# Expert-loop synchronisation: seeding of the scatter semaphores, dropped cross-job waits and a moved one-hot block on the vector engine

A Trainium2 kernel in raw Bass, reviewed for correctness before it was run.

## The reference

~~~python
import math
import jax, jax.numpy as jnp
from jax import lax
import numpy as np
D_MODEL = 1024
BATCH = 1
SEQ = 256
DEPTH = 1
CHUNK = 64
HEAD_DIM = 64
ATTN_SCALE = HEAD_DIM ** -0.5
RMS_EPS = 1e-5
DIFF_HEADS = D_MODEL // (2 * HEAD_DIM)
DIFF_V_DIM = 2 * HEAD_DIM
DIFF_QK_WIDTH = DIFF_HEADS * 2 * HEAD_DIM
DIFF_V_WIDTH = DIFF_HEADS * DIFF_V_DIM
Q_BLOCK = 128
SWA_Q_HEADS = D_MODEL // HEAD_DIM
SWA_KV_HEADS = SWA_Q_HEADS // 8
SWA_GROUP = SWA_Q_HEADS // SWA_KV_HEADS
SWA_WINDOW = 128
SWA_WINDOW_CHUNKS = SWA_WINDOW // CHUNK
SWA_Q_WIDTH = SWA_Q_HEADS * HEAD_DIM
SWA_KV_WIDTH = SWA_KV_HEADS * HEAD_DIM
NUM_BUCKETS = 32
MAX_DISTANCE = 128
N_BIAS_HEADS = 2 * DIFF_HEADS + SWA_Q_HEADS
N_BRANCHES = 2
SPLIT_SIZES = (DIFF_QK_WIDTH, DIFF_QK_WIDTH, DIFF_V_WIDTH, SWA_Q_WIDTH, SWA_KV_WIDTH, SWA_KV_WIDTH, N_BRANCHES * D_MODEL)
IN_WIDTH = 3 * DIFF_QK_WIDTH + SWA_Q_WIDTH + 2 * SWA_KV_WIDTH + N_BRANCHES * D_MODEL
N_EXPERTS = 32
TOP_K = 4
D_EXPERT = D_MODEL
SWIGLU_ALPHA = 1.702
SWIGLU_LIMIT = 7.0
kernel_name = "hybrid_diffattn_swa_sinks_moe_block"
def rms_norm(x, g):
    xf = x.astype(jnp.float32)
    y = xf * lax.rsqrt(jnp.mean(xf * xf, axis=-1, keepdims=True) + RMS_EPS)
    return (y * g.astype(jnp.float32)).astype(x.dtype)
def t5_bucket(rel):
    nb = NUM_BUCKETS // 2
    max_exact = nb // 2
    ret = jnp.where(rel > 0, nb, 0).astype(jnp.int32)
    n = jnp.abs(rel)
    nf = jnp.maximum(n, 1).astype(jnp.float32)
    large = max_exact + (jnp.log(nf / max_exact) / math.log(MAX_DISTANCE / max_exact) * (nb - max_exact)).astype(jnp.int32)
    large = jnp.minimum(large, nb - 1)
    return ret + jnp.where(n < max_exact, n, large)
def diff_attention(q, k, v, lam, bias_table, subln_g, lambda_init):
    B, S, H = q.shape[0], q.shape[1], q.shape[2]
    nblk = S // Q_BLOCK
    qb = q.reshape(B, nblk, Q_BLOCK, H, 2, HEAD_DIM).transpose(1, 0, 2, 3, 4, 5)
    kpos = jnp.arange(S, dtype=jnp.int32)
    def one_block(args):
        q_blk, blk = args
        qpos = blk * Q_BLOCK + jnp.arange(Q_BLOCK, dtype=jnp.int32)
        rel = kpos[None, :] - qpos[:, None]
        bias = bias_table[t5_bucket(rel)].astype(jnp.float32)
        bias = bias.reshape(Q_BLOCK, S, H, 2).transpose(2, 3, 0, 1)
        allowed = (kpos[None, :] // CHUNK) <= (qpos[:, None] // CHUNK)
        s = jnp.einsum('bqhmd,bkhmd->bhmqk', q_blk, k).astype(jnp.float32) * ATTN_SCALE + bias
        s = jnp.where(allowed, s, -jnp.inf)
        p = jax.nn.softmax(s, axis=-1)
        p = p[:, :, 0] - lam * p[:, :, 1]
        return jnp.einsum('bhqk,bkhe->bqhe', p.astype(v.dtype), v)
    out = lax.map(one_block, (qb, jnp.arange(nblk, dtype=jnp.int32)))
    out = out.transpose(1, 0, 2, 3, 4).reshape(B, S, H, DIFF_V_DIM)
    out = rms_norm(out, subln_g) * (1.0 - lambda_init)
    return out.reshape(B, S, H * DIFF_V_DIM)
def shift_chunks(xc, w):
    if w == 0:
        return xc
    pad = [(0, 0), (w, 0)] + [(0, 0)] * (xc.ndim - 2)
    return jnp.pad(xc, pad)[:, :xc.shape[1]]
def swa_attention(q, k, v, sinks, bias_table):
    B, S = q.shape[0], q.shape[1]
    nC = S // CHUNK
    W = SWA_WINDOW_CHUNKS * CHUNK
    qc = q.reshape(B, nC, CHUNK, SWA_KV_HEADS, SWA_GROUP, HEAD_DIM)
    kc = k.reshape(B, nC, CHUNK, SWA_KV_HEADS, HEAD_DIM)
    vc = v.reshape(B, nC, CHUNK, SWA_KV_HEADS, HEAD_DIM)
    offsets = range(SWA_WINDOW_CHUNKS - 1, -1, -1)
    kw = jnp.concatenate([shift_chunks(kc, w) for w in offsets], axis=2)
    vw = jnp.concatenate([shift_chunks(vc, w) for w in offsets], axis=2)
    i = jnp.arange(CHUNK, dtype=jnp.int32)
    j = jnp.arange(W, dtype=jnp.int32)
    rel = j[None, :] - (SWA_WINDOW_CHUNKS - 1) * CHUNK - i[:, None]
    bias = bias_table[t5_bucket(rel)].astype(jnp.float32)
    bias = bias.transpose(2, 0, 1).reshape(SWA_KV_HEADS, SWA_GROUP, CHUNK, W)
    c = jnp.arange(nC, dtype=jnp.int32)
    valid = (c[:, None] - (SWA_WINDOW_CHUNKS - 1) + j[None, :] // CHUNK) >= 0
    valid = valid.reshape(1, nC, 1, 1, 1, W)
    s = jnp.einsum('bcqkgd,bcjkd->bckgqj', qc, kw).astype(jnp.float32) * ATTN_SCALE + bias
    s = jnp.where(valid, s, -jnp.inf)
    sink = jnp.broadcast_to(sinks.astype(jnp.float32).reshape(1, 1, SWA_KV_HEADS, SWA_GROUP, 1, 1), s.shape[:-1] + (1,))
    p = jax.nn.softmax(jnp.concatenate([s, sink], axis=-1), axis=-1)[..., :-1]
    o = jnp.einsum('bckgqj,bcjkd->bcqkgd', p.astype(v.dtype), vw)
    return o.reshape(B, S, SWA_Q_HEADS * HEAD_DIM)
def moe_ffn(h, router_w, router_b, w_gate_up, b_gate_up, w_down, b_down):
    B, S, D = h.shape
    t = h.reshape(B * S, D)
    logits = (t @ router_w + router_b).astype(jnp.float32)
    top_vals, top_idx = lax.top_k(logits, TOP_K)
    top_w = jax.nn.softmax(top_vals, axis=-1)
    combine = jnp.sum(jax.nn.one_hot(top_idx, N_EXPERTS, dtype=jnp.float32) * top_w[..., None], axis=1)
    out = jnp.zeros((B * S, D), jnp.float32)
    for e in range(N_EXPERTS):
        gu = t @ w_gate_up[e] + b_gate_up[e]
        gate = jnp.minimum(gu[:, ::2], SWIGLU_LIMIT)
        up = jnp.clip(gu[:, 1::2], -SWIGLU_LIMIT, SWIGLU_LIMIT)
        act = (up + 1.0) * gate * jax.nn.sigmoid(gate * SWIGLU_ALPHA)
        y = act @ w_down[e] + b_down[e]
        out = out + combine[:, e:e + 1] * y.astype(jnp.float32)
    return out.astype(h.dtype).reshape(B, S, D)
def setup_inputs(seed: int = 0) -> dict:
    key = jax.random.key(seed)
    ks = jax.random.split(key, 24)
    def nrm(k, shape, scale):
        return jax.random.normal(k, shape, jnp.float32) * scale
    def gain(k, shape):
        return 1.0 + nrm(k, shape, 0.02)
    L = DEPTH
    return {
        'x': nrm(ks[0], (BATCH, SEQ, D_MODEL), 1.0),
        'attn_norm_g': gain(ks[1], (L, D_MODEL)),
        'w_in': nrm(ks[2], (L, D_MODEL, IN_WIDTH), D_MODEL ** -0.5),
        'diff_q_norm_g': gain(ks[3], (L, HEAD_DIM)),
        'diff_k_norm_g': gain(ks[4], (L, HEAD_DIM)),
        'diff_lambda_q1': nrm(ks[5], (L, HEAD_DIM), 0.1),
        'diff_lambda_k1': nrm(ks[6], (L, HEAD_DIM), 0.1),
        'diff_lambda_q2': nrm(ks[7], (L, HEAD_DIM), 0.1),
        'diff_lambda_k2': nrm(ks[8], (L, HEAD_DIM), 0.1),
        'diff_subln_g': gain(ks[9], (L, DIFF_V_DIM)),
        'swa_q_norm_g': gain(ks[10], (L, HEAD_DIM)),
        'swa_k_norm_g': gain(ks[11], (L, HEAD_DIM)),
        'swa_sinks': nrm(ks[12], (L, SWA_Q_HEADS), 0.5),
        'rel_bias_table': nrm(ks[13], (NUM_BUCKETS, N_BIAS_HEADS), 0.1),
        'w_out': nrm(ks[14], (L, D_MODEL, D_MODEL), D_MODEL ** -0.5),
        'ffn_norm_g': gain(ks[15], (L, D_MODEL)),
        'router_w': nrm(ks[16], (L, D_MODEL, N_EXPERTS), D_MODEL ** -0.5),
        'router_b': nrm(ks[17], (L, N_EXPERTS), 0.01),
        'expert_w_gate_up': nrm(ks[18], (L, N_EXPERTS, D_MODEL, 2 * D_EXPERT), D_MODEL ** -0.5),
        'expert_b_gate_up': nrm(ks[19], (L, N_EXPERTS, 2 * D_EXPERT), 0.01),
        'expert_w_down': nrm(ks[20], (L, N_EXPERTS, D_EXPERT, D_MODEL), D_EXPERT ** -0.5),
        'expert_b_down': nrm(ks[21], (L, N_EXPERTS, D_MODEL), 0.01),
    }
def reference(x, attn_norm_g, w_in, diff_q_norm_g, diff_k_norm_g, diff_lambda_q1, diff_lambda_k1, diff_lambda_q2, diff_lambda_k2, diff_subln_g, swa_q_norm_g, swa_k_norm_g, swa_sinks, rel_bias_table, w_out, ffn_norm_g, router_w, router_b, expert_w_gate_up, expert_b_gate_up, expert_w_down, expert_b_down):
    B, S, _ = x.shape
    split_at = [int(o) for o in np.cumsum(SPLIT_SIZES)[:-1]]
    bias_a = rel_bias_table[:, :2 * DIFF_HEADS]
    bias_b = rel_bias_table[:, 2 * DIFF_HEADS:]
    for l in range(DEPTH):
        lambda_init = 0.8 - 0.6 * math.exp(-0.3 * l)
        h = rms_norm(x, attn_norm_g[l])
        proj = jnp.einsum('bsd,de->bse', h, w_in[l])
        qa, ka, va, qb, kb, vb, gate_pre = jnp.split(proj, split_at, axis=-1)
        qa = rms_norm(qa.reshape(B, S, DIFF_HEADS, 2, HEAD_DIM), diff_q_norm_g[l])
        ka = rms_norm(ka.reshape(B, S, DIFF_HEADS, 2, HEAD_DIM), diff_k_norm_g[l])
        va = va.reshape(B, S, DIFF_HEADS, DIFF_V_DIM)
        lam = (jnp.exp(jnp.sum(diff_lambda_q1[l].astype(jnp.float32) * diff_lambda_k1[l].astype(jnp.float32)))
               - jnp.exp(jnp.sum(diff_lambda_q2[l].astype(jnp.float32) * diff_lambda_k2[l].astype(jnp.float32)))
               + lambda_init)
        ya = diff_attention(qa, ka, va, lam, bias_a, diff_subln_g[l], lambda_init)
        qb = rms_norm(qb.reshape(B, S, SWA_Q_HEADS, HEAD_DIM), swa_q_norm_g[l])
        kb = rms_norm(kb.reshape(B, S, SWA_KV_HEADS, HEAD_DIM), swa_k_norm_g[l])
        yb = swa_attention(qb, kb, vb, swa_sinks[l], bias_b)
        g = jax.nn.sigmoid(gate_pre.astype(jnp.float32)).reshape(B, S, N_BRANCHES, D_MODEL).astype(x.dtype)
        mix = g[:, :, 0] * ya + g[:, :, 1] * yb
        x = x + jnp.einsum('bsd,de->bse', mix, w_out[l])
        x = x + moe_ffn(rms_norm(x, ffn_norm_g[l]), router_w[l], router_b[l], expert_w_gate_up[l], expert_b_gate_up[l], expert_w_down[l], expert_b_down[l])
    return x
_drawn_inputs = setup_inputs
def setup_inputs(seed=0):
    import zlib
    import numpy as np
    out = dict(_drawn_inputs(seed))
    spreads = {}
    factors = {'diff_lambda_q1': 31.392,
     'swa_q_norm_g': 2.846,
     'swa_k_norm_g': 6.193,
     'swa_sinks': 4.582,
     'expert_b_gate_up': 8.0,
     'expert_b_down': 8.0,
     'diff_k_norm_g': 3.424}
    for name, (base, spread) in spreads.items():
        noise = np.random.default_rng([zlib.crc32(name.encode()), seed]).standard_normal(out[name].shape)
        drawn = base * np.exp(spread * noise) if base else spread * noise
        out[name] = __import__('jax').numpy.asarray(drawn.astype(out[name].dtype))
    for name, factor in factors.items():
        out[name] = (out[name] * factor).astype(out[name].dtype)
    return out
~~~

## The kernel before

This version passed the check below.

Parts that the change does not touch are left out, as marked.

~~~python
import numpy as np
import concourse.bass as bass
from concourse import mybir
from contextlib import ExitStack
D = 1024
SEQ = 256
P = 128
TT = SEQ // P
KB = D // P
HD = 64
NH_DIFF = D // (2 * HD)
NH_SWA = D // HD
NBUCKET = 32
NE = 32
TOPK = 4
CH = 512
RING = 6
SLOTS = 64
PAIRS = NE // 2
TURNS = SEQ // SLOTS
EPS = 1e-5
LAMBDA_INIT = 0.2
LIMIT, ALPHA = 7.0, 1.702
MASKED = -1e30
IN_W = 3 * D + D + 4 * HD + 2 * D
N_IN = -(-IN_W // CH)
N_OUT = D // CH
FIRST_EXPERT_CHUNK = N_IN + N_OUT
GU_CHUNKS = 2 * D // CH
DN_CHUNKS = D // CH
JOB_CHUNKS = 2 * (GU_CHUNKS + DN_CHUNKS)
LINE = 384
N_GAINS = 2 * KB + 4
Q_A, K_A, V_A, Q_B, KV_B = 0, D // CH, 2 * D // CH, 3 * D // CH, 4 * D // CH
N_UNITS = N_IN * TT
NORMED = [c for c in range(N_IN) if c < V_A or Q_B <= c <= KV_B]
ITEMS = NH_DIFF + NH_SWA // 2
ITEM0_SLOT = 2 * Q_B
N_SLOTS = ITEM0_SLOT + ITEMS + 3
# ... lines 40 to 54 left out
def build(nc, x, attn_g, w_in, dq_g, dk_g, lq1, lk1, lq2, lk2, sub_g, sq_g, sk_g, sinks, table,
          w_out, ffn_g, router_w, router_b, w_gu, b_gu, w_dn, b_dn, one_hot, out):
    F, BF, I32, U32 = mybir.dt.float32, mybir.dt.bfloat16, mybir.dt.int32, mybir.dt.uint32
    ALU, ACT, AX = mybir.AluOpType, mybir.ActivationFunctionType, mybir.AxisListType
    ctx = ExitStack()
    with ctx:
        def sb(name, shape, dt=F):
            return ctx.enter_context(nc.sbuf_tensor(name, shape, dt))
        def sem(name):
            return ctx.enter_context(nc.semaphore(name))
        bias_line = nc.dram_tensor("bias_line", [NH_DIFF * 2 + NH_SWA, P, LINE], F, kind="Internal").ap()
# ... lines 66 to 139 left out
        wrec = sb("wrec", [P, TT])
        comb = e_flat[:, 256:256 + TT * TURNS * NE].rearrange("p (t a e) -> p t a e", t=TT, a=TURNS)
        n_key = TURNS * NE + 2
        key = e_flat[:, 1024:1024 + TT * n_key].rearrange("p (t k) -> p t k", t=TT)
        combT = pT_flat[0:NE, 0:SEQ]
        iota_e = sb("iota_e", [P, NE])
        iota_s = sb("iota_s", [P, SLOTS])
        cmax = sb("cmax", [1, 2])
        jobs_i = sb("jobs_i", [1, 1], I32)
        oneh = pT_flat[:, 256:256 + TT * 2 * SLOTS].rearrange("p (t s) -> p t s", t=TT)
        onew = pT_flat[:, 512:512 + TT * 2 * SLOTS].rearrange("p (t s) -> p t s", t=TT)
        onewT = pT_flat[:, 768:768 + SEQ]
        sel_base = sb("sel_base", [96, 2 * SLOTS])
        sel_pair = sb("sel_pair", [96, PAIRS + 1])
        sel = sb("sel", [96, 2 * SLOTS], BF)
        bank = [ctx.enter_context(nc.psum_tensor(f"bank{i}", [P, CH], F)) for i in range(8)]
        PROJ = bank[0:2]
        QT = bank[2]
        S = bank[3:5]
        PT = bank[5:7]
        O = bank[7]
        TR = [bank[3:5], bank[5:7]]
        LG = [bank[2], bank[0]]
        GU = bank[0:2]
        Y = bank[2:4]
        Z = bank[4:6]
        XG = bank[6:8]
        x_in = [sem(f"x_in{t}") for t in range(TT)]
        chunk_in = [sem(f"chunk_in{i}") for i in range(RING)]
        gains_in, lam_in, line_parts_in, misc_in, bgu_in = (
            sem(n) for n in ("gains_in", "lam_in", "line_parts_in", "misc_in", "bgu_in"))
        bdn_in, line_out = sem("bdn_in"), sem("line_out")
        bt_in = [sem(f"bt_in{i}") for i in range(3)]
        bt_ready = sem("bt_ready")
        consts, pool_chain, dve_chain = sem("consts"), sem("pool_chain"), sem("dve_chain")
        line_mm, line_sb = sem("line_mm"), sem("line_sb")
        lam_dots, lam_exps, gains_scaled = sem("lam_dots"), sem("lam_exps"), sem("gains_scaled")
        mixT1_ready, gains_mm = sem("mixT1_ready"), sem("gains_mm")
        xsq, xrs, h_ready, hT_mm, hT_ready = (sem(n) for n in ("xsq", "xrs", "h_ready", "hT_mm", "hT_ready"))
        proj_mm, proj_act, proj_dve = sem("proj_mm"), sem("proj_act"), sem("proj_dve")
        ss_ready, rs_ready, qt_mm, qt_ready = (sem(n) for n in ("ss_ready", "rs_ready", "qt_mm", "qt_ready"))
        s_mm, s_read, nmax_ready, exp_ready, p_ready = (
            sem(n) for n in ("s_mm", "s_read", "nmax_ready", "exp_ready", "p_ready"))
        pT_mm, pT_ready, o_mm, o_ss, o_rs, o_read = (
            sem(n) for n in ("pT_mm", "pT_ready", "o_mm", "o_ss", "o_rs", "o_read"))
        sig_g, mix_ready, mixT_mm, mixT_ready, out_mm, x1_ready = (
            sem(n) for n in ("sig_g", "mix_ready", "mixT_mm", "mixT_ready", "out_mm", "x1_ready"))
        x1sq, x1rs, h2_ready, h2T_mm, h2T_ready = (
            sem(n) for n in ("x1sq", "x1rs", "h2_ready", "h2T_mm", "h2T_ready"))
        route_mm, logit_ready, wexp_ready, mask_ready, pos_mm, comb_ready, jobs_ready = (
            sem(n) for n in ("route_mm", "logit_ready", "wexp_ready", "mask_ready", "pos_mm",
                             "comb_ready", "jobs_ready"))
        combT_mm, combT_ready, bdn_mm, acc_ready = (
            sem(n) for n in ("combT_mm", "combT_ready", "bdn_mm", "acc_ready"))
        cleared, oneh_ready, onew_ready, gather_mm, xgT_ready, onewT_mm, onewT_ready, sel_ready = (
            sem(n) for n in ("cleared", "oneh_ready", "onew_ready", "gather_mm", "xgT_ready",
                             "onewT_mm", "onewT_ready", "sel_ready"))
        chunks_used, gate_ready, gu_read, prod_ready, sigm_ready, act_ready, actT_mm, actT_ready = (
            sem(n) for n in ("chunks_used", "gate_ready", "gu_read", "prod_ready", "sigm_ready",
                             "act_ready", "actT_mm", "actT_ready"))
        y_ready, scat_mm, scat_read, stored = (sem(n) for n in ("y_ready", "scat_mm", "scat_read", "stored"))
        def chunk_wait(eng, g, turns=0):
            eng.wait_ge(chunk_in[g % RING], 16 * (g // RING + 1) + 16 * turns)
        def row_blocks(w, c0, cols):
            return w[:, c0:c0 + cols].rearrange("(k p) n -> p k n", p=P)
        def item_operands(k):
            if k < NH_DIFF:
                return qT_a[:, k, :], kT_a[:, k, :]
            b = k - NH_DIFF
            return qT_b[:, b, :], kT_b[:, b // (NH_SWA // 4), :]
        def item_needs(k):
            if k < NH_DIFF:
                return normed_before(TT * (K_A + k // 4) + TT)
            return normed_before(TT * KV_B + TT)
        block = ctx.enter_context(nc.Block())
        @block.sync
        def _(sp):
# ... lines 217 to 221 left out
            for g in range(FIRST_EXPERT_CHUNK):
                if g >= RING:
                    sp.wait_ge(proj_mm, TT * (g - RING + 1))
                if g < N_IN:
                    load(g, row_blocks(w_in[0], g * CH, unit_width(g)))
                else:
                    load(g, row_blocks(w_out[0], (g - N_IN) * CH, CH))
            def job_chunk(pair, m):
                ex = 2 * pair + m % 2
                if m < 2 * GU_CHUNKS:
                    w, c0 = w_gu, (m // 2) * CH
                    cols = 2 * D
                else:
                    w, c0 = w_dn, (m // 2 - GU_CHUNKS) * CH
                    cols = D
                return w[0, bass.ds(ex, 1), :, c0:c0 + CH].rearrange("a (k p) n -> p (a k) n", p=P)
            for m in range(JOB_CHUNKS):
                old = FIRST_EXPERT_CHUNK + m - RING
                if old < N_IN:
                    sp.wait_ge(proj_mm, TT * (old + 1))
                elif old < FIRST_EXPERT_CHUNK:
                    sp.wait_ge(out_mm, TT + 1 + old - N_IN)
                else:
                    sp.wait_ge(chunks_used, old - FIRST_EXPERT_CHUNK + 1)
                load(FIRST_EXPERT_CHUNK + m, job_chunk(0, m))
# ... lines 247 to 252 left out
            sp.wait_ge(jobs_ready, 1)
            n_jobs = sp.value_load(jobs_i[0:1, 0:1], min_val=PAIRS, max_val=PAIRS * TURNS)
            with sp.If(n_jobs > PAIRS):
                with sp.Fori(1, TURNS) as turn:
                    with sp.Fori(0, PAIRS) as i:
                        job_loads(turn * PAIRS + i, i)
            sp.wait_ge(scat_read, 4 * n_jobs + 4)
            for t in range(TT):
                sp.dma_start(out[0, t * P:(t + 1) * P, :], xres[:, t, :]).then_inc(stored, 16)
            sp.wait_ge(stored, 16 * TT)
        @block.gpsimd
        def _(pool):
# ... lines 265 to 269 left out
            def bcast(src, n):
                return bass.AP(src.tensor, src.offset, [[0, P], [1, n]])
            pool.dma_start(tab[:, :], table[:, :]).then_inc(line_parts_in, 16)
            pool.dma_start(oh, one_hot[:, :]).then_inc(line_parts_in, 16)
# ... lines 274 to 291 left out
            nc.gpsimd.iota(iota_e[:, :], [[1, NE]], base=0, channel_multiplier=0,
                           allow_small_or_imprecise_dtypes=True).then_inc(consts, 1)
            nc.gpsimd.iota(iota_s[:, :], [[1, SLOTS]], base=1, channel_multiplier=0,
                           allow_small_or_imprecise_dtypes=True).then_inc(consts, 1)
            for r in range(3):
# ... lines 297 to 366 left out
        def _(act):
# ... lines 368 to 372 left out
            for i, v in enumerate((lq1, lk1, lq2, lk2)):
                act.dma_start(lamv[:, i, :], bass.AP(v.tensor, v.offset, [[0, P], [1, HD]])).then_inc(lam_in, 16)
            for t in range(TT):
                act.wait_ge(x_in[t], 16)
# ... lines 377 to 380 left out
            act.wait_ge(line_sb, 1)
            act.dma_start(bias_line, pT[0:NBUCKET, 0, 0, :].unsqueeze(1).to_broadcast([NBUCKET, P, LINE])).then_inc(line_out, 16)
            act.wait_ge(lam_dots, 1)
            nc.scalar.activation(lams[:, 2:4], lams[:, 0:2], ACT.Exp).then_inc(lam_exps, 1)
# ... lines 385 to 475 left out
            def job_act(job):
# ... lines 477 to 482 left out
                def act_out(n):
                    act.wait_ge(actT_mm, 4 * job + n + 1)
                    if n == GU_CHUNKS - 1:
                        nc.scalar.activation(onewT[:, :], Z[1][:, 2 * P:4 * P], ACT.Copy).then_inc(onewT_ready, 1)
                    nc.scalar.activation(actT[:, 2 * n:2 * n + 2, :],
                                         Z[n % 2][:, 0:2 * P].rearrange("p (b s) -> p b s", b=2),
                                         ACT.Copy).then_inc(actT_ready, 1)
                sigmoid(0)
                sigmoid(1)
# ... lines 492 to 497 left out
                for d in range(DN_CHUNKS):
                    act.wait_ge(chunks_used, JOB_CHUNKS * job + 2 * (GU_CHUNKS + d + 1))
                    nc.scalar.activation(y_sb[:, d * CH:(d + 1) * CH], Y[d][:, :], ACT.Copy).then_inc(y_ready, 1)
            with act.Fori(0, PAIRS) as i:
                job_act(i)
# ... lines 503 to 508 left out
        def _(dve):
# ... lines 510 to 520 left out
            for t in range(TT):
                dve.wait_ge(xrs, t + 1)
                nc.vector.tensor_scalar(h[:, t, :], xres[:, t, :], rsx[:, t:t + 1], None, ALU.mult).then_inc(h_ready, 1)
            dve.wait_ge(gains_mm, 1)
            gt = QT[:, 0:N_GAINS]
            nc.vector.tensor_scalar(g2[:, :], gt[:, KB:2 * KB], float(D) ** 0.5, None, ALU.mult).then_inc(gains_scaled, 1)
            nc.vector.tensor_copy(gh[:, 0:4:2], gt[:, 2 * KB:N_GAINS:2]).then_inc(gains_scaled, 1)
            nc.vector.tensor_scalar(gh[:, 1:4:2], gt[:, 2 * KB + 1:N_GAINS:2], float(HD) ** 0.5, None, ALU.mult).then_inc(gains_scaled, 1)
            link(nc.vector.tensor_scalar(g1[:, :], gt[:, 0:KB], float(D) ** 0.5, None, ALU.mult))
            for t in range(TT):
                for b in range(2):
                    dve.wait_ge(hT_mm, 2 * t + b + 1)
                    nc.vector.tensor_tensor(tT[:, 4 * b:4 * b + 4, t * P:(t + 1) * P],
                                            TR[t][b][:, :].rearrange("p (b s) -> p b s", b=4),
                                            g1[:, 4 * b:4 * b + 4].unsqueeze(2).to_broadcast([P, 4, P]),
                                            ALU.mult).then_inc(hT_ready, 1)
            dve.wait_ge(lam_exps, 1)
            link(nc.vector.tensor_tensor(lams[:, 4:5], lams[:, 2:3], lams[:, 3:4], ALU.subtract))
# ... lines 539 to 551 left out
            def norm_scale(u):
# ... lines 553 to 557 left out
                if c == KV_B:
                    src = PROJ[t][:, 0:2 * HD].rearrange("p (j d) -> p j d", j=2)
                    dst = qn[:, n % 2, 0:4 * HD].rearrange("p (j r d) -> p r j d", j=2, r=2)
                    r = rs[:, n % 2, 0:2].unsqueeze(2).to_broadcast([P, 2, HD])
                    nc.vector.tensor_tensor(dst[:, 0], src, r, ALU.mult)
                    nc.vector.tensor_tensor(dst[:, 1], src, r, ALU.mult).then_inc(proj_dve, 1)
                else:
                    nc.vector.tensor_tensor(qn[:, n % 2, :].rearrange("p (g d) -> p g d", d=HD),
                                            PROJ[t][:, :].rearrange("p (g d) -> p g d", d=HD),
                                            rs[:, n % 2, :].unsqueeze(2).to_broadcast([P, 8, HD]),
                                            ALU.mult).then_inc(proj_dve, 1)
            def item_scores(k):
                b = k % 2
# ... lines 571 to 581 left out
                if k >= NH_DIFF:
                    hh = 2 * (k - NH_DIFF)
                    link(nc.vector.tensor_tensor(rmax[:, b], rmax[:, b],
                                                 sink[:, hh:hh + 2].unsqueeze(2).to_broadcast([P, 2, TT]), ALU.max))
                nc.vector.tensor_scalar(nmax[:, b], rmax[:, b], -1.0, None, ALU.mult).then_inc(nmax_ready, 1)
            def item_probs(k):
                b = k % 2
                dve.wait_ge(exp_ready, k + 1)
                if k < NH_DIFF:
                    link(nc.vector.reciprocal(rden[:, b], dsum[:, b]))
                    link(nc.vector.tensor_scalar(lr[:, :], rden[:, b, 1, :], lam, None, ALU.mult))
                    for t, c0, c1 in ((0, 0, P), (1, P, 3 * P)):
                        link(nc.vector.tensor_scalar(e[:, b, 1, c0:c1], e[:, b, 1, c0:c1], lr[:, t:t + 1], None, ALU.mult))
                        last = nc.vector.scalar_tensor_tensor(e[:, b, 0, c0:c1], e[:, b, 0, c0:c1], rden[:, b, 0, t:t + 1],
                                                              e[:, b, 1, c0:c1], ALU.mult, ALU.subtract)
                    last.then_inc(p_ready, 1)
                else:
                    link(nc.vector.tensor_tensor(dsum[:, b], dsum[:, b], esink[:, b], ALU.add))
                    nc.vector.reciprocal(rden[:, b], dsum[:, b]).then_inc(p_ready, 1)
            def item_out(k):
                if k < NH_DIFF:
                    dve.wait_ge(o_rs, k + 1)
                    for t in range(TT):
                        last = nc.vector.scalar_tensor_tensor(va[:, t, k * P:(k + 1) * P], O[:, t * P:(t + 1) * P],
                                                              rso[:, t:t + 1], gsub[:, :], ALU.mult, ALU.mult)
                    last.then_inc(o_read, 1)
                else:
                    dve.wait_ge(o_mm, k + 1)
                    dve.wait_ge(p_ready, k + 1)
                    b0 = (k - NH_DIFF) * P
                    nc.vector.tensor_tensor(yb[:, :, b0:b0 + P].rearrange("p t (m d) -> p t m d", m=2),
                                            O[:, 0:2 * P].rearrange("p (t m d) -> p t m d", t=TT, m=2),
                                            rden[:, k % 2].rearrange("p m t -> p t m").unsqueeze(3).to_broadcast([P, TT, 2, HD]),
                                            ALU.mult).then_inc(o_read, 1)
            for s in range(N_SLOTS):
                k = s - ITEM0_SLOT
# ... lines 618 to 628 left out
            for t in range(TT):
                dve.wait_ge(sig_g, t + 1)
                ga, gb = gates[:, t, 0:D], gates[:, t, D:2 * D]
                nc.vector.tensor_tensor(ga, ga, va[:, t, :], ALU.mult)
                link(nc.vector.tensor_tensor(gb, gb, yb[:, t, :], ALU.mult))
                nc.vector.tensor_tensor(ga, ga, gb, ALU.add).then_inc(mix_ready, 1)
            for b in range(2):
                dve.wait_ge(mixT_mm, 3 + b)
                nc.vector.tensor_copy(tT[:, 4 * b:4 * b + 4, P:2 * P],
                                      TR[1][b][:, :].rearrange("p (b s) -> p b s", b=4)).then_inc(mixT1_ready, 1)
            for t in range(TT):
                for d in range(N_OUT):
                    dve.wait_ge(out_mm, N_OUT * t + d + 1)
                    xs = xres[:, t, d * CH:(d + 1) * CH]
                    nc.vector.tensor_tensor(xs, xs, PROJ[d][:, :], ALU.add).then_inc(x1_ready, 1)
                dve.wait_ge(x1rs, t + 1)
                nc.vector.tensor_scalar(h2[:, t, :], xres[:, t, :], rsx[:, TT + t:TT + t + 1], None,
                                        ALU.mult).then_inc(h2_ready, 1)
            nc.vector.memset(y_sb, 0.0)
            nc.vector.memset(onewT[:, :], 0.0).then_inc(cleared, 1)
            for t in range(TT):
                for b in range(2):
                    dve.wait_ge(h2T_mm, 2 * t + b + 1)
                    nc.vector.tensor_tensor(tT[:, 4 * b:4 * b + 4, t * P:(t + 1) * P],
                                            TR[t][b][:, :].rearrange("p (b s) -> p b s", b=4),
                                            g2[:, 4 * b:4 * b + 4].unsqueeze(2).to_broadcast([P, 4, P]),
                                            ALU.mult).then_inc(h2T_ready, 1)
            for t in range(TT):
                dve.wait_ge(route_mm, t + 1)
                link(nc.vector.tensor_tensor(logit[:, t, :], LG[t][:, 0:NE], rb[:, :], ALU.add))
                link(nc.vector.max(top[:, t, :], logit[:, t, :]))
                nc.vector.tensor_scalar(nv1[:, t:t + 1], top[:, t, 0:1], -1.0, None, ALU.mult).then_inc(logit_ready, 1)
                link(nc.vector.max_index(topi[:, t, :], top[:, t, :], logit[:, t, :]))
            link(nc.vector.tensor_copy(topf[:, :, :], topi[:, :, :]))
            link(nc.vector.memset(key[:, :, TURNS * NE:], 0.0))
            dve.wait_ge(consts, 8)
            for t in range(TT):
                last = nc.vector.tensor_tensor(hit[:, t], iota_e[:, :].unsqueeze(1).to_broadcast([P, TOPK, NE]),
                                               topf[:, t, 0:TOPK].unsqueeze(2).to_broadcast([P, TOPK, NE]), ALU.is_equal)
            link(last)
            for t in range(TT):
# ... lines 670 to 672 left out
            for t in range(TT):
                dve.wait_ge(wexp_ready, t + 1)
                last = nc.vector.tensor_tensor_reduce(out=wexp[:, t, :], in0=wexp[:, t, :], in1=mask[:, t, :], scale=1.0,
                                                      scalar=0.0, op0=ALU.mult, op1=ALU.add, accum_out=wsum[:, t:t + 1])
            link(last)
            link(nc.vector.reciprocal(wrec[:, :], wsum[:, :]))
            for t in range(TT):
                nc.vector.tensor_scalar(comb[:, t], wexp[:, t, :].unsqueeze(1).to_broadcast([P, TURNS, NE]),
                                        wrec[:, t:t + 1], None, ALU.mult).then_inc(comb_ready, 1)
            dve.wait_ge(pos_mm, 1)
            link(nc.vector.scalar_tensor_tensor(key[:, :, 0:NE], O[:, 0:TT * NE].rearrange("p (t e) -> p t e", t=TT), 1.0,
                                                mask[:, :, :], ALU.add, ALU.mult))
            for turn in range(1, TURNS):
                last = nc.vector.tensor_scalar(key[:, :, turn * NE:(turn + 1) * NE], key[:, :, 0:NE],
                                               -float(SLOTS * turn), None, ALU.add)
            link(last)
            def one_hot_of(job):
                k2 = key[:, :, bass.ds(2 * job, 2)].unsqueeze(3).to_broadcast([P, TT, 2, SLOTS])
                io = iota_s[:, :].unsqueeze(1).unsqueeze(1).to_broadcast([P, TT, 2, SLOTS])
                return nc.vector.tensor_tensor(oneh[:, :, :].rearrange("p t (a s) -> p t a s", a=2), io, k2, ALU.is_equal)
            def select(pair):
                return nc.vector.tensor_tensor(sel[:, :], sel_base[:, :],
                                               sel_pair[:, bass.ds(pair, 1)].to_broadcast([96, 2 * SLOTS]), ALU.is_equal)
            one_hot_of(0).then_inc(oneh_ready, 1)
            select(0).then_inc(sel_ready, 1)
            link(nc.vector.tensor_reduce(cmax[:, 0:1], O[0:1, 2 * NE:3 * NE], AX.X, ALU.max))
            link(nc.vector.tensor_scalar(cmax[:, 0:1], cmax[:, 0:1], float(SLOTS), float(PAIRS * (TURNS - 1)),
                                         ALU.is_gt, ALU.mult))
            nc.vector.tensor_scalar(jobs_i[:, :], cmax[:, 0:1], float(PAIRS), None, ALU.add).then_inc(jobs_ready, 1)
            dve.wait_ge(combT_mm, 1)
            nc.vector.tensor_copy(combT[:, :], QT[0:NE, 2 * P:4 * P]).then_inc(combT_ready, 1)
            def xg_out(n):
                for b in range(2):
                    dve.wait_ge(gather_mm, 2 * n + b + 1)
                    nc.vector.tensor_tensor(xgT[:, 4 * b:4 * b + 4, :], XG[b][:, :].rearrange("p (b s) -> p b s", b=4),
                                            g2[:, 4 * b:4 * b + 4].unsqueeze(2).to_broadcast([P, 4, P]),
                                            ALU.mult).then_inc(xgT_ready, 1)
            xg_out(0)
            for t in range(TT):
                for d in range(2):
                    dve.wait_ge(bdn_mm, 2 * t + d + 1)
                    xs = xres[:, t, d * CH:(d + 1) * CH]
                    nc.vector.tensor_tensor(xs, xs, PROJ[d][:, :], ALU.add).then_inc(acc_ready, 1)
            dve.wait_ge(acc_ready, 4)
            def scatter_out(job, q):
                t, d = divmod(q, 2)
                dve.wait_ge(scat_mm, 4 * job + q + 1)
                xs = xres[:, t, d * CH:(d + 1) * CH]
                nc.vector.tensor_tensor(xs, xs, Z[q % 2][:, :], ALU.add).then_inc(scat_read, 1)
            def job_dve(job, pair):
                dve.wait_ge(oneh_ready, job + 1)
                dve.wait_ge(onewT_mm, job)
                w2 = comb[:, :, :, :].rearrange("p t a e -> p t (a e)")[:, :, bass.ds(2 * job, 2)]
                nc.vector.tensor_tensor(onew[:, :, :].rearrange("p t (a s) -> p t a s", a=2),
                                        oneh[:, :, :].rearrange("p t (a s) -> p t a s", a=2),
                                        w2.unsqueeze(3).to_broadcast([P, TT, 2, SLOTS]), ALU.mult).then_inc(onew_ready, 1)
                dve.wait_ge(gather_mm, 2 * job + 2)
                dve.wait_ge(onew_ready, job + 1)
                one_hot_of(job + 1).then_inc(oneh_ready, 1)
                def swiglu(n):
                    src = GU[n % 2][:, :].rearrange("p (f g) -> p g f", g=2)
                    dve.wait_ge(chunks_used, JOB_CHUNKS * job + 2 * (n + 1))
                    nc.vector.tensor_scalar(gate_c[:, n % 2, :], src[:, 0], LIMIT, None, ALU.min).then_inc(gate_ready, 1)
                    nc.vector.tensor_scalar(up_c[:, n % 2, :], src[:, 1], LIMIT, -LIMIT, ALU.min, ALU.max).then_inc(gu_read, 1)
                    dve.wait_ge(gate_ready, 4 * job + n + 1)
                    dve.wait_ge(gu_read, 4 * job + n + 1)
                    nc.vector.scalar_tensor_tensor(prod[:, n % 2, :], up_c[:, n % 2, :], 1.0, gate_c[:, n % 2, :],
                                                   ALU.add, ALU.mult).then_inc(prod_ready, 1)
                    dve.wait_ge(prod_ready, 4 * job + n + 1)
                    dve.wait_ge(sigm_ready, 4 * job + n + 1)
                    if n >= 1:
                        dve.wait_ge(actT_mm, 4 * job + n - 1)
                    nc.vector.tensor_tensor(act_sb[:, n % 2, :], prod[:, n % 2, :], sigm[:, n % 2, :],
                                            ALU.mult).then_inc(act_ready, 1)
                swiglu(0)
                for q in range(4):
                    scatter_out(job, q)
                for n in range(1, GU_CHUNKS):
                    swiglu(n)
                select(pair + 1).then_inc(sel_ready, 1)
                for b in range(2):
                    dve.wait_ge(gather_mm, 2 * job + 2 + b + 1)
                    nc.vector.tensor_tensor(xgT[:, 4 * b:4 * b + 4, :], XG[b][:, :].rearrange("p (b s) -> p b s", b=4),
                                            g2[:, 4 * b:4 * b + 4].unsqueeze(2).to_broadcast([P, 4, P]),
                                            ALU.mult).then_inc(xgT_ready, 1)
            with dve.Fori(0, PAIRS) as i:
                job_dve(i, i)
            dve.wait_ge(jobs_ready, 1)
            n_jobs = dve.value_load(jobs_i[0:1, 0:1], min_val=PAIRS, max_val=PAIRS * TURNS)
            with dve.If(n_jobs > PAIRS):
                with dve.Fori(1, TURNS) as turn:
                    with dve.Fori(0, PAIRS) as i:
                        job_dve(turn * PAIRS + i, i)
            for q in range(4):
                scatter_out(n_jobs, q)
        @block.tensor
        def _(pe):
# ... lines 770 to 784 left out
            def project(u):
# ... lines 786 to 789 left out
                if c == 0:
                    pe.wait_ge(hT_ready, 2 * t + 2)
                else:
                    pe.wait_ge(proj_act, u - 1)
                    if is_normed(u - 2):
# ... lines 795 to 799 left out
            def qk_transpose(u):
                n = normed_before(u)
                pe.wait_ge(proj_dve, n + 1)
                if n:
                    pe.wait_ge(qt_ready, n)
                transposes(QT, qn[:, n % 2, :], 2 if u // TT == KV_B else 4).then_inc(qt_mm, 1)
            def item_s(k):
                q, kt = item_operands(k)
# ... lines 808 to 815 left out
            def item_t(k):
                pe.wait_ge(p_ready, k + 1)
                if k:
                    pe.wait_ge(pT_ready, k)
                for m in range(1 if k < NH_DIFF else 2):
                    last = transposes(PT[m], e[:, k % 2, m, :], 3)
                last.then_inc(pT_mm, 1)
            def item_pv(k):
# ... lines 824 to 827 left out
                if k < NH_DIFF:
# ... lines 829 to 831 left out
                    last = mm(O[:, P:2 * P], p_t[:, 0, 2 * P:3 * P], v[1], False, True)
                else:
                    j = (k - NH_DIFF) // (NH_SWA // 4)
                    v = [vb[:, t, j * HD:(j + 1) * HD] for t in range(TT)]
# ... lines 836 to 859 left out
            for t in range(TT):
                pe.wait_ge(mixT_ready if t == 0 else mixT1_ready, 2)
                for d in range(N_OUT):
                    if t == 0:
                        chunk_wait(pe, N_IN + d)
                    else:
                        pe.wait_ge(x1_ready, d + 1)
                    for kk in range(KB):
# ... lines 868 to 887 left out
            for t in range(TT):
                last = nc.tensor.transpose(QT[0:NE, (2 + t) * P:(3 + t) * P], comb[:, t, 0, :], ident[:, :])
            last.then_inc(combT_mm, 1)
            def gather():
                for b in range(2):
                    for kk in range(4 * b, 4 * b + 4):
                        for t in range(TT):
                            last = mm(XG[b][:, (kk % 4) * P:(kk % 4 + 1) * P], h2[:, t, kk * P:(kk + 1) * P], oneh[:, t, :],
                                      t == 0, t == TT - 1)
                    last.then_inc(gather_mm, 1)
            pe.wait_ge(oneh_ready, 1)
            pe.wait_ge(jobs_ready, 1)
            gather()
            pe.wait_ge(combT_ready, 1)
            pe.wait_ge(bdn_in, 16)
            for t in range(TT):
                for d in range(2):
                    if t == 1:
                        pe.wait_ge(acc_ready, d + 1)
                    mm(PROJ[d][:, :], combT[:, t * P:(t + 1) * P], bdn[:, d * CH:(d + 1) * CH]).then_inc(bdn_mm, 1)
            def scatter(job):
                for q in range(4):
                    t, d = divmod(q, 2)
                    if q < 2:
                        pe.wait_ge(actT_ready, 4 * job)
                    else:
                        pe.wait_ge(scat_read, 4 * job + q - 1)
                    mm(Z[q % 2][:, :], onewT[:, t * P:(t + 1) * P], y_sb[:, d * CH:(d + 1) * CH]).then_inc(scat_mm, 1)
            def pair_products(ps, lhsT, g0, turns, last_inc):
                chunk_wait(pe, g0, turns)
                chunk_wait(pe, g0 + 1, turns)
                for kk in range(KB):
                    for a in range(2):
                        half = slice(SLOTS * a, SLOTS * (a + 1))
                        last = nc.tensor.matmul(ps[half, :], lhsT[:, kk, half], ring[:, (g0 + a) % RING, kk, :],
                                                start=kk == 0 and not last_inc, stop=kk == KB - 1)
                last.then_inc(chunks_used, 2)
            def job_pe(job):
                turns = (JOB_CHUNKS // RING) * job
                def gate_up(n):
                    if n >= 1:
                        pe.wait_ge(gu_read, 4 * job + n - 1)
                    nc.tensor.matmul(GU[n % 2][:, :], sel[:, :], b3[:, n * CH:(n + 1) * CH], start=True, stop=False)
                    pair_products(GU[n % 2], xgT, FIRST_EXPERT_CHUNK + 2 * n, turns, True)
                def act_transpose(n):
                    pe.wait_ge(act_ready, 4 * job + n + 1)
                    if n < 2:
                        pe.wait_ge(scat_read, 4 * job + 3 + n)
                    else:
                        pe.wait_ge(actT_ready, 4 * job + n - 1)
                    for b in range(2):
                        last = nc.tensor.transpose(Z[n % 2][:, b * P:(b + 1) * P], act_sb[:, n % 2, b * P:(b + 1) * P], ident[:, :])
                    last.then_inc(actT_mm, 1)
                pe.wait_ge(xgT_ready, 2 * job + 2)
                pe.wait_ge(sel_ready, job + 1)
                gate_up(0)
                pe.wait_ge(y_ready, 2 * job)
                pe.wait_ge(onewT_ready, job)
                scatter(job)
                gate_up(1)
                act_transpose(0)
                gate_up(2)
                act_transpose(1)
                gate_up(3)
                act_transpose(2)
                pe.wait_ge(oneh_ready, job + 2)
                gather()
                pe.wait_ge(onew_ready, job + 1)
                pe.wait_ge(actT_ready, 4 * job + 2)
                for t in range(TT):
                    last = nc.tensor.transpose(Z[1][:, (2 + t) * P:(3 + t) * P], onew[:, t, :], ident[:, :])
                last.then_inc(onewT_mm, 1)
                act_transpose(3)
                pe.wait_ge(actT_ready, 4 * job + 4)
                for d in range(DN_CHUNKS):
                    pair_products(Y[d], actT, FIRST_EXPERT_CHUNK + 2 * (GU_CHUNKS + d), turns, False)
            pe.wait_ge(cleared, 1)
            pe.wait_ge(consts, 8)
            pe.wait_ge(x1_ready, 4)
            pe.wait_ge(acc_ready, 4)
            with pe.Fori(0, PAIRS) as i:
                job_pe(i)
            pe.wait_ge(jobs_ready, 1)
            n_jobs = pe.value_load(jobs_i[0:1, 0:1], min_val=PAIRS, max_val=PAIRS * TURNS)
            with pe.If(n_jobs > PAIRS):
                with pe.Fori(PAIRS, PAIRS * TURNS) as i:
                    job_pe(i)
            pe.wait_ge(y_ready, 2 * n_jobs)
            pe.wait_ge(onewT_ready, n_jobs)
            scatter(n_jobs)
_INS = ['x', 'attn_norm_g', 'w_in', 'diff_q_norm_g', 'diff_k_norm_g', 'diff_lambda_q1', 'diff_lambda_k1',
        'diff_lambda_q2', 'diff_lambda_k2', 'diff_subln_g', 'swa_q_norm_g', 'swa_k_norm_g', 'swa_sinks',
        'rel_bias_table', 'w_out', 'ffn_norm_g', 'router_w', 'router_b', 'expert_w_gate_up',
        'expert_b_gate_up', 'expert_w_down', 'expert_b_down']
def kernel(**inputs):
    import concourse.bacc as _bacc
    from concourse.bass_utils import run_bass_kernel_spmd as _run
    nc = _bacc.Bacc("TRN2", target_bir_lowering=False, num_devices=1)
    arrays, args = {}, []
    for name in _INS + ['bucket_one_hot']:
        a = bucket_one_hot() if name == 'bucket_one_hot' else np.ascontiguousarray(inputs[name])
        arrays[f"in_{name}"] = a
        args.append(nc.dram_tensor(f"in_{name}", a.shape, mybir.dt.from_np(a.dtype), kind="ExternalInput").ap())
    args.append(nc.dram_tensor("out_0", (1, SEQ, D), mybir.dt.float32, kind="ExternalOutput").ap())
    build(nc, *args)
    r = _run(nc, [arrays], core_ids=[0])
    return r.results[0]["out_0"]
~~~

## The change

The change trims waits that the expert loop is meant to get already from other waits, and takes vector work off the path to the first SwiGLU of each job. The separate `cleared` semaphore goes away: the two memsets pre-load `y_ready` with 2 and `onewT_ready` with 1, so job 0's scatter waits like every other job's. The weighted one-hot and the next job's one-hot are built after `swiglu(0)` and the four `scatter_out` calls instead of at the start of the job.

~~~diff
--- before.py
+++ after.py
@@ -190,10 +190,10 @@
             sem(n) for n in ("route_mm", "logit_ready", "wexp_ready", "mask_ready", "pos_mm",
                              "comb_ready", "jobs_ready"))
         combT_mm, combT_ready, bdn_mm, acc_ready = (
             sem(n) for n in ("combT_mm", "combT_ready", "bdn_mm", "acc_ready"))
-        cleared, oneh_ready, onew_ready, gather_mm, xgT_ready, onewT_mm, onewT_ready, sel_ready = (
-            sem(n) for n in ("cleared", "oneh_ready", "onew_ready", "gather_mm", "xgT_ready",
+        oneh_ready, onew_ready, gather_mm, xgT_ready, onewT_mm, onewT_ready, sel_ready = (
+            sem(n) for n in ("oneh_ready", "onew_ready", "gather_mm", "xgT_ready",
                              "onewT_mm", "onewT_ready", "sel_ready"))
         chunks_used, gate_ready, gu_read, prod_ready, sigm_ready, act_ready, actT_mm, actT_ready = (
             sem(n) for n in ("chunks_used", "gate_ready", "gu_read", "prod_ready", "sigm_ready",
                              "act_ready", "actT_mm", "actT_ready"))
@@ -643,10 +643,10 @@
                     nc.vector.tensor_tensor(xs, xs, PROJ[d][:, :], ALU.add).then_inc(x1_ready, 1)
                 dve.wait_ge(x1rs, t + 1)
                 nc.vector.tensor_scalar(h2[:, t, :], xres[:, t, :], rsx[:, TT + t:TT + t + 1], None,
                                         ALU.mult).then_inc(h2_ready, 1)
-            nc.vector.memset(y_sb, 0.0)
-            nc.vector.memset(onewT[:, :], 0.0).then_inc(cleared, 1)
+            nc.vector.memset(y_sb, 0.0).then_inc(y_ready, 2)
+            nc.vector.memset(onewT[:, :], 0.0).then_inc(onewT_ready, 1)
             for t in range(TT):
                 for b in range(2):
                     dve.wait_ge(h2T_mm, 2 * t + b + 1)
                     nc.vector.tensor_tensor(tT[:, 4 * b:4 * b + 4, t * P:(t + 1) * P],
@@ -719,17 +719,8 @@
                 dve.wait_ge(scat_mm, 4 * job + q + 1)
                 xs = xres[:, t, d * CH:(d + 1) * CH]
                 nc.vector.tensor_tensor(xs, xs, Z[q % 2][:, :], ALU.add).then_inc(scat_read, 1)
             def job_dve(job, pair):
-                dve.wait_ge(oneh_ready, job + 1)
-                dve.wait_ge(onewT_mm, job)
-                w2 = comb[:, :, :, :].rearrange("p t a e -> p t (a e)")[:, :, bass.ds(2 * job, 2)]
-                nc.vector.tensor_tensor(onew[:, :, :].rearrange("p t (a s) -> p t a s", a=2),
-                                        oneh[:, :, :].rearrange("p t (a s) -> p t a s", a=2),
-                                        w2.unsqueeze(3).to_broadcast([P, TT, 2, SLOTS]), ALU.mult).then_inc(onew_ready, 1)
-                dve.wait_ge(gather_mm, 2 * job + 2)
-                dve.wait_ge(onew_ready, job + 1)
-                one_hot_of(job + 1).then_inc(oneh_ready, 1)
                 def swiglu(n):
                     src = GU[n % 2][:, :].rearrange("p (f g) -> p g f", g=2)
                     dve.wait_ge(chunks_used, JOB_CHUNKS * job + 2 * (n + 1))
                     nc.vector.tensor_scalar(gate_c[:, n % 2, :], src[:, 0], LIMIT, None, ALU.min).then_inc(gate_ready, 1)
@@ -739,15 +730,23 @@
                     nc.vector.scalar_tensor_tensor(prod[:, n % 2, :], up_c[:, n % 2, :], 1.0, gate_c[:, n % 2, :],
                                                    ALU.add, ALU.mult).then_inc(prod_ready, 1)
                     dve.wait_ge(prod_ready, 4 * job + n + 1)
                     dve.wait_ge(sigm_ready, 4 * job + n + 1)
-                    if n >= 1:
+                    if n >= 2:
                         dve.wait_ge(actT_mm, 4 * job + n - 1)
                     nc.vector.tensor_tensor(act_sb[:, n % 2, :], prod[:, n % 2, :], sigm[:, n % 2, :],
                                             ALU.mult).then_inc(act_ready, 1)
                 swiglu(0)
                 for q in range(4):
                     scatter_out(job, q)
+                dve.wait_ge(oneh_ready, job + 1)
+                w2 = comb[:, :, :, :].rearrange("p t a e -> p t (a e)")[:, :, bass.ds(2 * job, 2)]
+                nc.vector.tensor_tensor(onew[:, :, :].rearrange("p t (a s) -> p t a s", a=2),
+                                        oneh[:, :, :].rearrange("p t (a s) -> p t a s", a=2),
+                                        w2.unsqueeze(3).to_broadcast([P, TT, 2, SLOTS]), ALU.mult).then_inc(onew_ready, 1)
+                dve.wait_ge(gather_mm, 2 * job + 2)
+                dve.wait_ge(onew_ready, job + 1)
+                one_hot_of(job + 1).then_inc(oneh_ready, 1)
                 for n in range(1, GU_CHUNKS):
                     swiglu(n)
                 select(pair + 1).then_inc(sel_ready, 1)
                 for b in range(2):
@@ -907,11 +906,9 @@
                     mm(PROJ[d][:, :], combT[:, t * P:(t + 1) * P], bdn[:, d * CH:(d + 1) * CH]).then_inc(bdn_mm, 1)
             def scatter(job):
                 for q in range(4):
                     t, d = divmod(q, 2)
-                    if q < 2:
-                        pe.wait_ge(actT_ready, 4 * job)
-                    else:
+                    if q >= 2:
                         pe.wait_ge(scat_read, 4 * job + q - 1)
                     mm(Z[q % 2][:, :], onewT[:, t * P:(t + 1) * P], y_sb[:, d * CH:(d + 1) * CH]).then_inc(scat_mm, 1)
             def pair_products(ps, lhsT, g0, turns, last_inc):
                 chunk_wait(pe, g0, turns)
@@ -924,9 +921,9 @@
                 last.then_inc(chunks_used, 2)
             def job_pe(job):
                 turns = (JOB_CHUNKS // RING) * job
                 def gate_up(n):
-                    if n >= 1:
+                    if n >= 2:
                         pe.wait_ge(gu_read, 4 * job + n - 1)
                     nc.tensor.matmul(GU[n % 2][:, :], sel[:, :], b3[:, n * CH:(n + 1) * CH], start=True, stop=False)
                     pair_products(GU[n % 2], xgT, FIRST_EXPERT_CHUNK + 2 * n, turns, True)
                 def act_transpose(n):
@@ -940,10 +937,10 @@
                     last.then_inc(actT_mm, 1)
                 pe.wait_ge(xgT_ready, 2 * job + 2)
                 pe.wait_ge(sel_ready, job + 1)
                 gate_up(0)
-                pe.wait_ge(y_ready, 2 * job)
-                pe.wait_ge(onewT_ready, job)
+                pe.wait_ge(y_ready, 2 * job + 2)
+                pe.wait_ge(onewT_ready, job + 1)
                 scatter(job)
                 gate_up(1)
                 act_transpose(0)
                 gate_up(2)
@@ -960,9 +957,8 @@
                 act_transpose(3)
                 pe.wait_ge(actT_ready, 4 * job + 4)
                 for d in range(DN_CHUNKS):
                     pair_products(Y[d], actT, FIRST_EXPERT_CHUNK + 2 * (GU_CHUNKS + d), turns, False)
-            pe.wait_ge(cleared, 1)
             pe.wait_ge(consts, 8)
             pe.wait_ge(x1_ready, 4)
             pe.wait_ge(acc_ready, 4)
             with pe.Fori(0, PAIRS) as i:
@@ -971,10 +967,10 @@
             n_jobs = pe.value_load(jobs_i[0:1, 0:1], min_val=PAIRS, max_val=PAIRS * TURNS)
             with pe.If(n_jobs > PAIRS):
                 with pe.Fori(PAIRS, PAIRS * TURNS) as i:
                     job_pe(i)
-            pe.wait_ge(y_ready, 2 * n_jobs)
-            pe.wait_ge(onewT_ready, n_jobs)
+            pe.wait_ge(y_ready, 2 * n_jobs + 2)
+            pe.wait_ge(onewT_ready, n_jobs + 1)
             scatter(n_jobs)
 _INS = ['x', 'attn_norm_g', 'w_in', 'diff_q_norm_g', 'diff_k_norm_g', 'diff_lambda_q1', 'diff_lambda_k1',
         'diff_lambda_q2', 'diff_lambda_k2', 'diff_subln_g', 'swa_q_norm_g', 'swa_k_norm_g', 'swa_sinks',
         'rel_bias_table', 'w_out', 'ffn_norm_g', 'router_w', 'router_b', 'expert_w_gate_up',
~~~

## The check

The check is the build for the chip, then a run in the instruction-level simulator with its race detector on. The run must end, and the outputs must be finite and agree with the reference within bounds. The ways it can end:

A. it passes
B. a data race: two accesses to the same memory (SBUF, PSUM or DRAM) that nothing orders, a PSUM bank conflict among them
C. a semaphore race: a wait that different increments can meet, or an increment or clear that is not ordered with a wait and can change what the wait sees
D. deadlock or hang: instructions wait on each other for ever, whether the build finds the cycle, the simulator stops, or the run times out
E. NaN or inf turns up in an output or on the way
F. wrong values: finite, but they differ from the reference by more than the check allows
G. a read of memory that was never written or still holds another tile's data, or an access out of bounds
H. the build refuses the kernel: no space, an operand or instruction that the hardware rules do not allow, or a check of the builder such as low-precision accumulation
I. the chip stops the program with an error

## The review, before the run

**Seeded semaphores (least trusted place).** `y_ready` and `onewT_ready` now have two incrementing engines.
- DVE gives `y_ready` +2 once, and ACT gives +2 per job. PE waits `2 * job + 2` before `scatter(job)` and `2 * n_jobs + 2` at the end, so each wait needs the seed and every earlier job.
- `onewT_ready` is seeded with 1 and gains 1 per job, against waits of `job + 1` and `n_jobs + 1`.
- ACT cannot run ahead and stand in for the seed. Its job-0 `y_ready` needs `chunks_used` from the down products. Its job-0 `onewT_ready` needs `actT_mm` >= 4. PE issues both after its waits for 2 and 1.
- The increments are therefore totally ordered: seed, PE wait, ACT. The same path orders the memsets before ACT's first overwrite of `y_sb` and `onewT`.
- An increment of 2 on one instruction already occurs in `last.then_inc(chunks_used, 2)`.

**Dropped `cleared` wait.** Only the scatter reads the cleared buffers, and it has the seeded waits. `gate_up(0)` may now start without `cleared`, but it does not touch them.

**`scatter` without `actT_ready >= 4*job`.** Z[0] and Z[1] were last read by ACT in job-1's `act_out(2)` and `act_out(3)`. PE already executed `pe.wait_ge(actT_ready, 4 * job + 4)` in job-1, which is the same value, 4·job. The `onewT` copy out of Z[1] is covered by `onewT_ready`. For job 0 the old threshold was 0. The final `scatter(n_jobs)` is covered by the last job's wait.

**`gate_up(1)` without `gu_read >= 4*job`.** The previous reader of GU[1] is `swiglu(3)` of job-1. PE's `act_transpose(3)` there waited `act_ready` >= 4·job. DVE posts that only after its own waits on `gate_ready` and `gu_read` for n=3. The n=2 and n=3 waits (4·job+1, 4·job+2) remain. Job 0's earlier use of these banks is closed by `pe.wait_ge(acc_ready, 4)`.

**`act_sb[:, 1]` at n=1.** Its previous reader is job-1's `act_transpose(3)`. DVE has already waited `chunks_used >= JOB_CHUNKS*job + 2` in `swiglu(0)`, and PE issues that `gate_up(0)` after the transpose. Slot 0 is covered the same way.

**`onew` without `onewT_mm >= job`.** The write now follows `scatter_out(job, 3)`, which waits `scat_mm >= 4*job + 4`. PE issues those matmuls after job-1's transposes of `onew`, and TensorE matmuls complete in program order. The old kernel leaned on the same order: `act_out(3)` reads the `onew` transpose behind `actT_mm`.

**`oneh`.** `gather_mm >= 2*job + 2` and `onew_ready >= job + 1` still precede `one_hot_of(job + 1)`, so both readers are finished. PE's gather still waits `oneh_ready >= job + 2`.

**Deadlock.** In job j, PE runs `gate_up(0)`, then scatter q0 and q1, then waits for `scat_read` 4j+1. DVE needs `gate_up(0)`, ACT's `sigmoid(0)` and scatter q0 to supply it. The moved block needs only a gather finished before the job. PE's next needs from DVE are `act_ready` 4j+1, `scat_read` 4j+3 and `gu_read` 4j+1. DVE supplies all of these before it depends on `gate_up(1)`. `oneh_ready` and `onew_ready` are consumed after `act_transpose(2)`, long after the moved block. No cycle appears, and the second turn's loops use the same bodies.

**Values and indices.** Arithmetic, shapes, dtypes and slices are unchanged. `key` keeps two zero columns for the one-hot past the last job. Job 0 scatters zeros from cleared buffers, as before.

**Residual doubts.** The left-out parts could still name `cleared`. A strict semaphore checker could object to two engines incrementing one semaphore, although the increments are ordered.

Chances: A 83%, B 5%, C 6%, D 2%, E 0.5%, F 1%, G 1%, H 1%, I 0.5%.
Forecast: A

## The result

The version passed the check.

## Which parts matter

Each of these was run through the same check:

- the change without its part at lines 743 to 750 (from `if n >= 1:`) of the kernel before: deadlocked ("DeadlockException: Deadlock detected! / simulate(): machine quiescent with 43 timeline(s) still parked — deadlock: /   core 0 I-1679: parked on SemWait { wait: SyncWait { sync_type: semaphore, id: 176, ant_name: Some("gather_mm"), wait_mode: sem_ge_reg, wait_value: None, wait_reg: Some("DVE_tmp_1676") }, receive_overhead_ns: 7 }")

## Why

**The seeds.** `y_ready` starts from the DVE memset's +2 and gains 2 per job from ACT. `onewT_ready` starts from 1 and gains 1 per job. PE waits `2 * job + 2` and `job + 1`, and `2 * n_jobs + 2` and `n_jobs + 1` after the loops, so the seed and every earlier job must all be in.

ACT cannot stand in for the seed. Its first `y_ready` increment needs `chunks_used` from job 0's down products, and its first `onewT_ready` increment needs `actT_mm` at 4. PE issues both sources after its waits for 2 and 1. Had the waits stayed at `2 * job`, job 1's threshold of 2 would have been met by the seed alone. Its scatter would then have read `y_sb` without waiting for ACT's job-0 copies (not run).

**Scatter into Z without `actT_ready`.** The dropped threshold for job j was 4j. In the job before, PE already waited `pe.wait_ge(actT_ready, 4 * job + 4)` ahead of the down products, and with that job's number this is 4j. For job 0 the old threshold was 0. The down products need that earlier wait themselves, since they read `actT`.

**`gate_up(1)` without `gu_read`.** The last reader of GU[1] is `swiglu(3)` of the job before. PE passed `act_transpose(3)` there, which needs `act_ready` 4j. DVE posts that after its own wait for `gu_read` 4j. The dropped wait asked for the same 4j.

**`act_sb` at n=1.** Slot 1 was last read by `act_transpose(3)` of the job before. `swiglu(0)` has since waited `chunks_used` from `gate_up(0)`, which PE issues after that transpose. The dropped threshold, `actT_mm` at 4j, was already met.

**`onew` without `onewT_mm`.** Here the move and the dropped wait depend on each other. At its old place at the head of the job, the last wait on PE's work in front of the `onew` write would have been the previous trip's `gather_mm` wait. PE runs `gather()` before it transposes `onew`, so that wait does not cover the transposes. Dropping the wait without moving the block would have left the write unordered with them (not run). After `swiglu(0)` and the four `scatter_out` calls, DVE has waited on `chunks_used` and `scat_mm` values that PE posts after those transposes.

**The hand-off of `oneh`.** The run with one part left out decides this place. That part holds both the `n >= 2` edit and the insertion of the moved block. Since another part deletes the block from the head of `job_dve`, the run had no block at all, and nothing in the loop incremented `oneh_ready`.

Count job 0. Before the loop, `one_hot_of(0)` brings `oneh_ready` to 1 and the first `gather()` brings `gather_mm` to 2. In PE's code `pe.wait_ge(oneh_ready, job + 2)` stands before `gather()`, so PE waits for 2 and the gather behind it never issues. In DVE's code the `xgT` wait follows `swiglu(3)` and `select`; it asks for `gather_mm` 3 and waits on PE. The tool reports a register-valued wait on `gather_mm`, held in a DVE register, which fits. In the passing version the block precedes DVE's `gather_mm` wait, and its own wait of `2 * job + 2` is met by a gather of an earlier trip or the one before the loop.

The other half of that part cannot explain the deadlock. With `n >= 1` the extra wait is `actT_mm` at 4j, which is already met.

**Not settled.** No run isolates the seeds, the Z wait, the GU wait or the `n >= 2` edit; those rest on counting and the pass as a whole. The excerpt names one of 43 parked timelines, so PE's position is derived. Nothing shown tells whether `n_jobs > PAIRS` held, so the second-turn loops may not have run.

## On a chip

The `onew` and `act_sb` reuse now leans on PE finishing its transposes before matmuls issued later; the Trainium skill page "TensorE: Matmul & The Clock Gate" states that matmuls start and complete in program order, but no chip run of this kernel is shown. Whether every GU and Z bank stays free of collisions at real engine timing rests on the code's wait chains alone.

## The review in hindsight

The forecast was right. The deciding step was to find, for each dropped cross-job wait, an earlier one that implies it, as in "which is the same value, 4·job" for Z and the `act_ready` chain for GU[1], together with the finding that ACT cannot supply the seed's count early.

The deadlock paragraph also held: "`oneh_ready` and `onew_ready` are consumed after `act_transpose(2)`, long after the moved block." The run without the inserted block hung with DVE waiting on `gather_mm`, as that hand-off predicts.

One real gap: the review showed that the new position makes `onew` safe, but did not say that the old position would have been unsafe without `onewT_mm`. There the last DVE wait on PE's work reaches no further than the gather, which PE runs before the transposes of `onew`. Its worry about two engines incrementing one semaphore was closed by its own ordering argument, and the check raised no objection.

## What to carry to other kernels

When a wait is removed, find an earlier wait on the same engine that already implies its threshold, and check that by numbers for the first trip, a middle trip and the code after the loop. When a block moves and loses a wait in the same change, judge both together. When a block that increments a semaphore moves, check that it still stands on its engine ahead of any wait whose producer needs that increment: with the one-hot block deleted and not reinserted, the run deadlocked.
